# S5 state-space layer and stick-breaking attention layer with paged-cache samples

A Trainium2 kernel in Tile, and a series of changes to it. Each change is traced through the code, then its result is given.

The kernel runs an S5 state-space layer and then an attention layer over 2048 prompt rows and 8 samples, splitting many operands into high and low parts for TensorE. In `phase_b2` a static loop over units scores keys by sigmoid (`score`), turns them into stick-breaking weights by a reversed product scan (`weigh`), transposes them (`back`) and multiplies them by values into the one-bank tile `psO` (`vals`). `gated` then finishes `y` and stores it to `yT`, while the generators `sample_vals` and `out_tiles` are advanced in small steps between units to fill the engines. Tiles rotate through a fixed number of slots per tag, and Tile derives semaphore waits from the tracked accesses. When all slots of a tag are taken, a new tile of it is written only after an earlier tile's last access has released its slot.

## The inputs

The reference program's inputs, by name, type and shape:

~~~text
x_prompt: float32 [1, 2048, 1024]
x_sample: float32 [8, 1, 1024]
c_prompt: float32 [1, 1024]
c_sample: float32 [8, 1024]
state_ssm_re: float32 [1, 8, 64, 64]
state_ssm_im: float32 [1, 8, 64, 64]
cache_k: float32 [160, 128, 16, 64]
cache_v: float32 [160, 128, 16, 64]
page_table: int32 [8, 16]
g_pre_a: float32 [1, 1024]
g_post_a: float32 [1, 1024]
w_mod_a: float32 [1, 1024, 3072]
b_mod_a: float32 [1, 3072]
w_in_a: float32 [1, 1024, 2048]
lam_re: float32 [1, 64, 64]
lam_im: float32 [1, 64, 64]
log_dt: float32 [1, 64]
bmat_re: float32 [1, 64, 64, 16]
bmat_im: float32 [1, 64, 64, 16]
cmat_re: float32 [1, 64, 16, 64]
cmat_im: float32 [1, 64, 16, 64]
d_skip: float32 [1, 1024]
w_glu: float32 [1, 1024, 1024]
b_glu: float32 [1, 1024]
w_out_a: float32 [1, 1024, 1024]
g_kv: float32 [1024]
w_mod_kv: float32 [1024, 2048]
b_mod_kv: float32 [2048]
w_kv: float32 [1024, 2048]
g_pre_b: float32 [1, 1024]
g_post_b: float32 [1, 1024]
w_mod_b: float32 [1, 1024, 3072]
b_mod_b: float32 [1, 3072]
w_in_b: float32 [1, 1024, 2048]
sb_bias: float32 [1, 16]
w_out_b: float32 [1, 1024, 1024]
~~~

## The kernel

This version passes the check below. Parts that the changes do not touch are left out, as marked.

~~~python
from contextlib import ExitStack
import numpy as np
import concourse.bass as bass
import concourse.tile as tile
from concourse import mybir
FT = mybir.dt.float32
FR = mybir.dt.float32r
BF = mybir.dt.bfloat16
I32 = mybir.dt.int32
AF = mybir.ActivationFunctionType
OP = mybir.AluOpType
PSUM = bass.MemoryType.PSUM
DRAM = bass.MemoryType.DRAM
D = 1024
SEQ = 2048
NS = 8
NG = 64
GC = 16
PS = 64
NH = 16
HD = 64
NPG = 16
KT = 8
NGP = NG // 2
CH = 256
NC1 = SEQ + NS
EPS = 1e-6
PW = 196
HS = 4
LAG = 3
GROUPS = ((3, 2), (7, 6), (5, 4), (1,), (0,))
OUT_STEPS = 15
def dram(ap, offset, dims):
    return bass.AP(tensor=ap.tensor, offset=ap.offset + offset, ap=[list(d) for d in dims])
class Kern:
    def __init__(self, tc, ins, outs, scr):
        self.tc, self.nc, self.I, self.O, self.scr = tc, tc.nc, ins, outs, scr
    def mm(self, out, lhsT, rhs, start, stop):
        self.nc.tensor.matmul(out, lhsT, rhs, start=start, stop=stop, skip_group_check=True)
    def tr(self, out, in_):
        n = in_.shape[0]
        b = in_.start_partition()
        self.nc.tensor.transpose(out, in_, self.idf[b:b + n, b:b + n])
    def rsqrt(self, pool, ss, n, m, tag):
        nc = self.nc
        v = pool.tile([128, m], FT, tag=tag + "v", name="rsv")[:n]
        y = pool.tile([128, m], FT, tag=tag + "y", name="rsy")[:n]
        t = pool.tile([128, m], FT, tag=tag + "t", name="rst")[:n]
        nc.vector.tensor_scalar(v, ss, 1.0 / D, EPS, OP.mult, OP.add)
        nc.vector.tensor_scalar(y.bitcast(I32), v.bitcast(I32), -0.5, 1597463007.0, OP.mult, OP.add)
        for _ in range(3):
            nc.vector.scalar_tensor_tensor(t, y, -0.5, y, OP.mult, OP.mult)
            nc.vector.tensor_tensor(t, t, v, OP.mult)
            nc.vector.scalar_tensor_tensor(y, t, 1.5, y, OP.add, OP.mult)
        return y
    def pool(self, ctx, name, bufs=1, side="left"):
        return ctx.enter_context(self.tc.tile_pool(name=name, bufs=bufs, side=side, reuse_waits="tile"))
    def run(self):
        with ExitStack() as ctx:
            tc = self.tc
            self.turns, self.X, self.V, self.Q = {}, {}, {}, {}
            self.cp = ctx.enter_context(tc.tile_pool(name="cp", bufs=1))
            with ExitStack() as c:
                with tc.tile_pool(name="ps", bufs=2, space=PSUM) as self.ps:
                    self.nC = 2
                    self.consts()
                    self.rp = ctx.enter_context(tc.tile_pool(name="rp", bufs=3))
# ... lines 68 to 71 left out
                with tc.tile_pool(name="ps1", bufs=5, space=PSUM, reuse_waits="tile") as self.ps:
# ... lines 73 to 75 left out
            self.ps = ctx.enter_context(tc.tile_pool(name="ps2", bufs=2, space=PSUM, reuse_waits="tile"))
            self.phase_b2()
    def consts(self):
        nc, cp = self.nc, self.cp
        self.idf = cp.tile([128, 128], FT, name="idf")
# ... lines 81 to 83 left out
        sel = cp.tile([128, 32], FT, name="sel")
        sel2 = cp.tile([128, 32], FT, name="sel2")
# ... lines 86 to 89 left out
        self.sel4 = cp.tile([128, 4], FT, name="sel4")
        nc.vector.tensor_reduce(self.sel4, self.idf.rearrange("p (a b) -> p a b", a=4), axis=mybir.AxisListType.X, op=OP.add)
        self.idb = cp.tile([128, 128], BF, name="idb")
        nc.vector.tensor_copy(self.idb, self.idf)
        self.msk = cp.tile([128, 256], BF, name="msk")
# ... lines 95 to 97 left out
        self.zero = cp.tile([128, 1], FT, name="zero")
        nc.vector.memset(self.zero, 0.0)
        self.one = cp.tile([128, 1], FT, name="one")
        nc.vector.memset(self.one, 1.0)
    def psA(self):
        return self.ps.tile([128, 512], FT, tag="A", name="psA")
    def psB(self):
        return self.ps.tile([128, 2, 512], FT, tag="B", name="psB")
    def psC(self):
        return self.ps.tile([128, 512], FT, tag="C", name="psC", bufs=self.nC)
    def psZ(self):
        return self.ps.tile([128, 512], FT, tag="Z", name="psZ", bufs=2)
    def vectors(self, pool):
        nc, I = self.nc, self.I
        rows = pool.tile([112, 128], FT, name="vrows")
# ... lines 113 to 121 left out
        self.vT = self.cp.tile([128, 112], FT, name="vT")
        nc.vector.tensor_copy(self.vT, p[:, :112])
    def silu_c(self, pool):
        nc, I = self.nc, self.I
        c = pool.tile([72, 128], FT, name="crow")
        nc.sync.dma_start(c[0:8], dram(I["c_prompt"], 0, [[128, 8], [1, 128]]))
        nc.sync.dma_start(c[8:72], dram(I["c_sample"], 0, [[128, 64], [1, 128]]))
        sg = pool.tile([72, 128], FT, name="csig")
# ... lines 130 to 134 left out
        self.cT = self.cp.tile([128, KT, 32], FT, name="cT")
        nc.vector.memset(self.cT, 0.0)
        nc.vector.tensor_copy(self.cT[:, :, 0:9], p[:, :72].rearrange("p (n k) -> p k n", k=KT))
    def mod_wide(self, pool, w, c0, width, kparts):
# ... lines 139 to 142 left out
        for q in range(kparts):
            wt = pool.tile([128, step, width], FT, tag="mw", name="mw", bufs=4)
# ... lines 145 to 149 left out
        m = pool.tile([128, width], FT, tag="msb", name="msb")
# ... lines 151 to 156 left out
    def mod_finish(self, p, dst, f0, nf, b_mod, g, one):
        nc = self.nc
        d = dst[:, f0:f0 + nf, :]
        sh = [128, nf, 9]
        nc.vector.tensor_add(d, p, self.vT[:, b_mod + f0:b_mod + f0 + nf, None].to_broadcast(sh))
        if g is not None:
            gg = self.vT[:, g + f0:g + f0 + nf, None].to_broadcast(sh)
            nc.vector.scalar_tensor_tensor(d, d, one, gg, OP.add, OP.mult)
    def mod_tiles(self, kind, n):
        return [self.cp.tile([128, KT, 9], FT, name=f"mod_{kind}{i}") for i in range(n)]
    def mods_later(self, pool, todo):
        nc = self.nc
        jobs = [(j, f) for j in todo for f in range(KT)]
        def load(j, f):
            w, c0 = j[0], j[1]
            ncols = w.shape[-1]
            ts = []
            for q in range(2):
                t = pool.tile([128, 4, 128], FT, tag="mw", name="mw", bufs=3)
                nc.sync.dma_start(t, dram(w, q * 512 * ncols + c0 + f * 128, [[ncols, 128], [128 * ncols, 4], [1, 128]]))
                ts.append(t)
            return ts
        def finish(m, j, f):
# ... lines 180 to 183 left out
            if gd is not None and f % 4 == 3:
# ... lines 185 to 187 left out
                r = self.rp.tile([128, 512], FT, tag="wraw", name="mrow")[:9]
# ... lines 189 to 192 left out
        for i, (j, f) in enumerate(jobs):
# ... lines 194 to 200 left out
            m = pool.tile([128, 128], FT, tag="msb", name="msb", bufs=2)
# ... lines 202 to 208 left out
    def s5_params(self, pool, pool2):
        nc, I, cp = self.nc, self.I, self.cp
        V = nc.vector
        n = [0]
        def t(shape=(128, NGP), dt=FT):
            n[0] += 1
            return pool.tile(list(shape), dt, name=f"s5t{n[0]}", tag=f"s5t{n[0]}")
# ... lines 216 to 220 left out
        raw = [pool.tile([32, 2048], FT, tag="s5raw", name="s5raw", bufs=4) for _ in range(4)]
# ... lines 222 to 228 left out
        for a in range(4):
            st = pool.tile([128, 128], FT, tag="s5h", name="s5h", bufs=4)
# ... lines 231 to 233 left out
        self.dcol = self.s5c.tile([64, NGP], FT, name="dcol")
# ... lines 235 to 243 left out
        MAGIC = 12582912.0
        def rnd(x, scale):
            k = t()
            V.tensor_scalar(k, x, scale, MAGIC, OP.mult, OP.add)
            V.tensor_scalar(k, k, MAGIC, None, OP.subtract)
            return k
# ... lines 250 to 295 left out
        W = t((128, 2, NGP))
        V.tensor_mul(W[:, 1], d1, sg)
        V.tensor_mul(W[:, 0], d2, sg)
        self.aP1 = self.s5c.tile([128, 2, NGP], FT, name="aP1")
# ... lines 300 to 317 left out
        PP = pool2.tile([128, NGP, PW], FT, name="PP")
# ... lines 319 to 395 left out
        self.h0S = self.s5c.tile([128, NS, NG], FT, name="h0S")
# ... lines 397 to 400 left out
        self.esamp = self.s5c.tile([128, 2, NGP, NS], FT, name="esamp")
        self.fin = self.s5c.tile([128, 2, NGP], FT, name="fin")
    def kpad_zero(self, pool):
        nc = self.nc
        zz = pool.tile([128, 112], FT, name="zz")
        nc.gpsimd.memset(zz, 0.0)
        self.kpad = self.scr("kpad", [NG, GC, 15, GC])
        nc.sync.dma_start(dram(self.kpad, 0, [[8 * 240, 128], [240, 8], [1, 112]]), zz[:, None, :].to_broadcast([128, 8, 112]))
    def s5_prep(self, gp):
        nc, sp = self.nc, self.sp
        V, G = nc.vector, nc.gpsimd
        tile_ = lambda shape, tag, bufs=1, dt=FT: sp.tile(shape, dt, tag=tag, name=tag, bufs=bufs)
        P = tile_([128, PW], "P", 3)
        nc.sync.dma_start(P, self.pd[:, gp])
        apr, api = P[:, 0:9], P[:, 9:18]
        C = P[:, 50:82].rearrange("p (r o) -> p r o", r=2)
        B = P[:, 18:50].rearrange("p (r c) -> p r c", r=2)
        w = P[:, 82:114].rearrange("p (r n) -> p r n", r=2)
        vr, vi = P[:, 114:130], P[:, 130:146]
        EP = tile_([128, 2, 8, 16], "EP")
# ... lines 421 to 443 left out
    def s5_mats(self, gp, P, EP, tab, F9):
        nc, sp = self.nc, self.sp
        V, G = nc.vector, nc.gpsimd
        tile_ = lambda shape, tag, bufs=1, dt=FT: sp.tile(shape, dt, tag=tag, name=tag, bufs=bufs)
# ... lines 448 to 458 left out
        T = tile_([128, 2, 128], "T", 2)
# ... lines 460 to 466 left out
    def s5_first(self, gp, P, wE, T, tab, F9):
        nc, sp = self.nc, self.sp
        V, G = nc.vector, nc.gpsimd
        tile_ = lambda shape, tag, bufs=1, dt=FT: sp.tile(shape, dt, tag=tag, name=tag, bufs=bufs)
        U = tile_([128, 2, 272], "U", 3)
# ... lines 472 to 496 left out
        S = tile_([128, 2, 272], "S", 2)
# ... lines 498 to 507 left out
    def s5_second(self, gp, T, U, F9, S):
        nc, sp = self.nc, self.sp
        yg = sp.tile([128, 2, 272], FT, tag="yg", name="yg", bufs=2)
# ... lines 511 to 519 left out
    def s5_states(self, pool):
# ... lines 521 to 523 left out
        ft = pool.tile([64, 128], FT, name="ft")
# ... lines 525 to 527 left out
        h0T = pool.tile([128, 2, NS, NGP], FT, name="h0T")
        for ri, nm in enumerate(("state_ssm_re", "state_ssm_im")):
            st = pool.tile([128, 2, 128], FT, tag="sst", name="s5h")
# ... lines 531 to 537 left out
        q1, q2 = pool.tile([128, NS, NGP], FT, name="q1"), pool.tile([128, NS, NGP], FT, name="q2")
        ar, ai = a[:, 0, None, :].to_broadcast(sh), a[:, 1, None, :].to_broadcast(sh)
        for ri, nm in enumerate(("s_ssm_re", "s_ssm_im")):
# ... lines 541 to 547 left out
            st = pool.tile([128, 2, 128], FT, tag="sst", name="sst")
            nc.scalar.activation(st, p[:, :256].rearrange("p (a b) -> p a b", a=2), AF.Copy)
            nc.sync.dma_start(dram(O[nm], 0, [[128, 128], [16384, 2], [1, 128]]), st)
    def split_w(self, pool, w, ncols, c0, width):
        nc = self.nc
        hi = pool.tile([128, KT, width], FR, tag="wh", name="wh", bufs=2)
        lo = pool.tile([128, KT, width], FR, tag="wl", name="wl", bufs=2)
        for q in range(2):
            raw = self.rp.tile([128, 4, width], FT, tag="wraw", name="wraw")
# ... lines 557 to 561 left out
    def fm(self, out, whi, wlo, cb, cols):
        n = 3 * KT
        i = 0
        for k in range(KT):
            for a, b in ((whi, 0), (whi, 1), (wlo, 0)):
                self.mm(out, a[:, k], self.h_part(cb, b, k, cols), i == 0, i == n - 1)
                i += 1
    def x_block(self, xp, xr, cb):
        nc, I = self.nc, self.I
        xt = []
        ss = xp.tile([128, 4], FT, tag="ss", name="ss", bufs=2)
        for i in range(4):
            j, H = 2 * cb + i // 2, i % 2
            x = xr.tile([128, D], FT, tag="x", name="x", bufs=4)
            nc.sync.dma_start(x, dram(I["x_prompt"], (H * 1024 + j) * D, [[8 * D, 128], [1, D]]))
            jk = xp.tile([128, D], BF, tag="h", name="jk", bufs=2)
# ... lines 578 to 583 left out
    def h_block(self, xp, cb, xt, sc, sh, ks):
        nc = self.nc
        for k in ks:
# ... lines 587 to 590 left out
            h = xp.tile([128, 512], FT, tag="h", name="h", bufs=2)
# ... lines 592 to 597 left out
    def h_part(self, cb, part, k, cols):
        t = self.h[cb][part]
        return t[k // 2][:, k % 2, cols] if cb < 2 else t[:, k, cols]
    def phase_a1(self):
# ... lines 602 to 609 left out
        with ExitStack() as c1:
            self.s5c = self.pool(c1, "s5c", side="right")
            self.dmask = self.s5c.tile([64, 16], FT, name="dmask")
# ... lines 613 to 616 left out
            self.h = [[[self.wr["w0"].tile([128, 2, 512], FR, tag=next(slots), name=f"h{cb}{g}") for _ in range(4)]
                       for g in "hl"] for cb in range(2)]
            W = lambda slot: self.split_w(wp, I["w_in_a"], 2 * D, slot * 128, 128)
            with ExitStack() as c2:
# ... lines 621 to 645 left out
                self.h += [[h23.tile([128, KT, n], FR, name=f"h{cb}{g}") for g in "hl"] for cb, n in ((2, 512), (3, 520))]
# ... lines 647 to 651 left out
                xs = xp.tile([128, D], FT, tag="x", name="xs", bufs=4)[:8]
# ... lines 653 to 661 left out
    def linear_u(self, ep, slot, w, cb):
        nc = self.nc
        fb = slot % 8
        for c0, n in (((0, 512),) if cb < 3 else ((0, 256), (256, 264))):
            p = self.psA()[:, :n]
            self.fm(p, w[0], w[1], cb, slice(c0, c0 + n))
            u = ep.tile([128, 512], FT, tag="u", name="u")
# ... lines 669 to 681 left out
    def linears(self, wp, ep, w):
        I = self.I
        W = lambda slot: self.split_w(wp, I["w_in_a"], 2 * D, slot * 128, 128)
# ... lines 685 to 731 left out
    def sample_cols(self, pool, xs, sc, sh, hhi, hlo, cols, extra=None):
        nc = self.nc
        ss = pool.tile([8, 1], FT, tag="sss", name="sss")
        nc.scalar.activation(self.rp.tile([128, D], BF, tag="wraw", name="jk")[:8], xs, AF.Square, accum_out=ss)
# ... lines 736 to 741 left out
        for s_, b_, hi, lo in ([(sc, sh, hhi, hlo)] + ([extra] if extra else [])):
            t = pool.tile([128, KT, 8], FT, tag="sct", name="sct")
# ... lines 744 to 747 left out
    def slots(self, slot):
        return [f"{slot}{g}{k}" for k in range(KT) for g in "hl"]
    def stage_w(self, slot, w, ncols, c0):
        nc = self.nc
        his, los = [], []
        for k in range(KT):
            his.append(self.wr[slot].tile([128, D], FR, tag=f"{slot}h{k}", name=f"{slot}h{k}"))
            los.append(self.wr[slot].tile([128, D], FR, tag=f"{slot}l{k}", name=f"{slot}l{k}"))
        self.W[slot] = his, los
        def load():
            for k in range(KT):
                for a in range(2):
                    raw = self.rp.tile([128, 512], FT, tag="wraw", name="wraw")
# ... lines 761 to 766 left out
    def load_w(self, *a):
        for _ in self.stage_w(*a):
            pass
    def fm_r(self, out, whi, wlo, c, hhi, hlo):
        n = 3 * KT
        i = 0
        for k in range(KT):
            for a, b in ((whi, hhi), (whi, hlo), (wlo, hhi)):
                self.mm(out, a[k][:, c], b[:, k], i == 0, i == n - 1)
                i += 1
    def tm_r(self, out, M, hhi, hlo, cols, whi, wlo):
        n = 3 * KT
        i = 0
        for k in range(KT):
            for a, b in ((hhi, whi), (hhi, wlo), (hlo, whi)):
                for h in range(2):
                    self.mm(out[h][:M], a[:, k, cols], b[k][:, h * 512:h * 512 + 512], i == 0, i == n - 1)
                i += 1
    def out_proj(self, xpool, M, yhi, ylo, cols, whi, wlo, x, G, dst):
# ... lines 786 to 790 left out
        ss = xpool.tile([128, 2], FT, tag="ss", name="ss")[:M]
        for h in range(2):
            jk = xpool.tile([128, 512], BF, tag="jk", name="jk")[:M]
# ... lines 794 to 796 left out
        for h in range(2):
            c = slice(h * 512, h * 512 + 512)
            xo = xpool.tile([128, 512], FT, tag="xo", name="xo")[:M]
# ... lines 800 to 802 left out
    def phase_a2(self, outer):
        nc, tc, I = self.nc, self.tc, self.I
        with ExitStack() as c2:
# ... lines 806 to 819 left out
            Ga = xp.tile([128, D], FT, name="Ga")
            nc.sync.dma_start(Ga, dram(self.gD, 0, [[0, 128], [1, D]]))
            bg = self.vo["b_glu"]
            def gate_in(H, jj):
                n = 264 if (H, jj) == (0, 0) else 256
                hi = gp.tile([128, KT, 264], FR, tag="ghi", name="ghi")
                lo = gp.tile([128, KT, 264], FR, tag="glo", name="glo")
                ts = []
                for k in range(KT):
                    t = gp.tile([128, 264], FT, tag="yg", name="yg", bufs=8)
# ... lines 830 to 837 left out
            for c, (H, jj) in enumerate(todo):
                n = 264 if c == 0 else 256
                yhi = yp.tile([128, KT, 264], FR, tag="yhi", name="yhi")
                ylo = yp.tile([128, KT, 264], FR, tag="ylo", name="ylo")
                hi, lo, ts = g
                for f in range(KT):
                    z = yp.tile([128, 264], FT, tag="z", name="z", bufs=2)
# ... lines 845 to 847 left out
                    sg = yp.tile([128, 264], FT, tag="sg", name="sg")[:, :n]
# ... lines 849 to 864 left out
                for q in range(2):
                    off = (H * 1024 + 2 * jj + q) * D
                    rows = [[8 * D, 128], [1, D]]
                    x = xp.tile([128, D], FT, tag="x", name="x", bufs=2)
# ... lines 869 to 875 left out
                if c == 0:
                    x, gs = (xp.tile([128, D], FT, tag="x", name="xs", bufs=2) for _ in range(2))
# ... lines 878 to 880 left out
    def load_cols(self, t, src, k, H, jj):
        nc = self.nc
        nc.sync.dma_start(t[:, 0:256].rearrange("p (q n) -> p q n", q=2),
                          dram(src, k * 128 * NC1 + 2 * jj * 256 + H * 128, [[NC1, 128], [256, 2], [1, 128]]))
        if (H, jj) == (0, 0):
            nc.sync.dma_start(t[:, 256:264], src[k * 128:k * 128 + 128, SEQ:NC1])
    def norm_rows(self, t):
        nc, xp = self.nc, self.xp
        xt = []
        ss = xp.tile([128, 2], FT, tag="ss", name="ss")
        for i in range(2):
            x = xp.tile([128, D], FT, tag="x", name="x", bufs=2)
            nc.sync.dma_start(x, self.x1[t * 256 + i * 128:t * 256 + i * 128 + 128])
            nc.scalar.activation(self.rp.tile([128, D], BF, tag="wraw", name="jk"), x, AF.Square, accum_out=ss[:, i:i + 1])
# ... lines 895 to 899 left out
    def norm_again(self, t):
        xt = [self.xp.tile([128, 4, 256], FT, tag="x", name="xn", bufs=2) for _ in range(2)]
        for a in range(2):
            self.nc.sync.dma_start(xt[a], dram(self.xnT, a * 512 * SEQ + t * 256, [[SEQ, 128], [128 * SEQ, 4], [1, 256]]))
        return xt
    def norm_cols(self, t, xt, mods, keep=None, kept=False):
        nc, xp, hp = self.nc, self.xp, self.hp
        sc, sh = mods
        hi, lo = (hp[t % 2].tile([128, KT, 264], FR, tag=f"{g}{t % 2}", name=f"{g}{t % 2}") for g in ("hi", "lo"))
        def go():
            for k in range(KT):
# ... lines 911 to 916 left out
                if keep:
                    o = keep.tile([128, 512], FT, tag="v", name="xn")[:, :256]
                    nc.scalar.activation(o, p, AF.Copy)
                    nc.sync.dma_start(self.xnT[k * 128:k * 128 + 128, t * 256:t * 256 + 256], o)
                h = xp.tile([128, 256], FT, tag="h", name="h", bufs=2)
# ... lines 922 to 925 left out
            if t == 1:
                xs = xp.tile([128, D], FT, tag="x", name="xs", bufs=2)[:8]
# ... lines 928 to 931 left out
    def phase_b1(self):
# ... lines 933 to 938 left out
        with ExitStack() as c:
# ... lines 940 to 945 left out
            def fm_block(f, n, h, w):
                p = self.psA()[:, :n]
                self.fm_r(p, *w, slice(f * 128, f * 128 + 128), *h)
                return p
            def parts_out(o, dst, f, t):
                for g in range(2):
                    if dst is self.kT:
                        d = dram(dst, (2 * f + g) * 128 * SEQ + t * 256, [[SEQ, HD], [HD * SEQ, 2], [1, 256]])
                    else:
                        d = dram(dst, (f * HD * 4 + g) * SEQ + t * 256, [[4 * SEQ, HD], [2 * SEQ, 2], [1, 256]])
                    nc.sync.dma_start(d, o[g * HD:g * HD + HD].bitcast(FT))
            def q_block(f, t, n, h):
                p = fm_block(f, n, h, self.W["w0"])
                o = op.tile([128, 2, 256], FR, tag="kq", name="kq")
                nc.scalar.activation(o[:, 0], p[:, :256], AF.Copy)
                nc.vector.tensor_sub(o[:, 1], p[:, :256], o[:, 0].bitcast(FT))
                parts_out(o, self.qT, f, t)
                if t == 1:
                    nc.vector.tensor_copy(scol[:, f], p[:, 256:264])
            def z_block(f, t, n, h):
                p = fm_block(f, n, h, self.W["w1"])
                z = op.tile([128, 264], FT, tag="kf", name="z")[:, :n]
                nc.scalar.activation(z, p, AF.Sigmoid)
                nc.vector.tensor_mul(z, z, p)
                nc.sync.dma_start(self.zbT[f * 128:f * 128 + 128, t * 256:t * 256 + 256], z[:, :256])
                if t == 1:
                    nc.sync.dma_start(self.zbT[f * 128:f * 128 + 128, SEQ:NC1], z[:, 256:264])
            def k_rows(f, t, kf):
                p = self.psC()
                for i in range(2):
                    self.tr(p[:, i * 128:i * 128 + 128], kf[:, i * 128:i * 128 + 128])
                pk = op.tile([128, 512], FT, tag="v", name="pk")[:, :256].rearrange("p (i f) -> p i f", i=2)
                nc.scalar.activation(pk, p[:, :256].rearrange("p (i f) -> p i f", i=2), AF.Copy)
                nc.sync.dma_start(dram(O["p_k"], t * 256 * D + f * 128, [[D, 128], [128 * D, 2], [1, 128]]), pk)
            late = []
            def k_block(f, t, n, h):
                p = fm_block(f, n, h, self.W["w0"])
                kf = op.tile([128, 264], FT, tag="kf", name="kf")
                nc.scalar.activation(kf[:, :n], p, AF.Copy)
                o = op.tile([128, 2, 256], FR, tag="kq", name="kq")
# ... lines 986 to 993 left out
            def v_block(i, t, h):
                M = 128 if i < 2 else 8
                p = [self.psA(), self.psA()]
                self.tm_r(p, M, *h, slice(i * 128, i * 128 + M), *self.W["w1"])
                for a in range(2):
                    v = op.tile([128, 512], FT, tag="v", name="v")[:M]
# ... lines 1000 to 1003 left out
            def sample_rows(dst):
                for half in range(2):
                    ps = self.psC()
                    for fi in range(4):
                        self.tr(ps[:8, fi * 128:fi * 128 + 128], scol[:, half * 4 + fi])
                    qo = op.tile([128, 512], FT, tag="v", name="qo")
                    nc.scalar.activation(qo[:8], ps[:8], AF.Copy)
                    nc.sync.dma_start(dram(dst, half * 512, [[D, 8], [1, 512]]), qo[:8])
            scol = hp1.tile([128, KT, 8], FT, name="scol")
# ... lines 1013 to 1018 left out
            def more():
                done[0] += 1
                while done[1] < total * done[0] // (13 * 16):
                    done[1] += 1
                    next(units, None)
# ... lines 1024 to 1069 left out
    def sample_setup(self):
        nc, I, cp = self.nc, self.I, self.cp
        self.pt = cp.tile([1, NS * NPG], I32, name="pt")
# ... lines 1073 to 1075 left out
        self.sbias = cp.tile([128, NH], FT, name="sbias")
        nc.sync.dma_start(self.sbias, dram(I["sb_bias"], 0, [[0, 128], [1, NH]]))
        self.scolb = cp.tile([128, 1], FT, name="scolb")
        nc.sync.dma_start(self.scolb, dram(I["sb_bias"], 0, [[0, 8], [1, 16], [1, 1]]))
        self.wsD = self.scr("wsD", [NS, 128, NPG * NH])
    def page(self, dst, cache, s, pg, c0, width):
        nc = self.nc
        ld, (r,) = nc.values_load_multi_w_load_instructions(
            self.pt[:, s * NPG + pg:s * NPG + pg + 1], engines=[mybir.EngineType.SP], min_val=0, max_val=self.npages - 1)
        if len(self.page_dmas) >= 8:
            info = mybir.DependencyInfo(mybir.DependencyClass.NoSync, mybir.DependencyReason.SCHED_ONLY)
            for i in ld:
                self.tc.add_manual_dep(i.ins, self.page_dmas[-8], info, reason="registers")
        d = nc.sync.dma_start(dst, cache[bass.ds(r, 1)].rearrange("a p h d -> (a p) (h d)")[:, c0:c0 + width])
        self.page_dmas.append(d.ins.name)
    def sample_keys(self, sp):
        nc, I = self.nc, self.I
        chain = iter(())
        for s in range(NS):
            zs = sp.tile([128, NPG, NH], FT, tag="zs", name="zs", bufs=2)
            for a in range(2):
                qb = sp.tile([128, 512], FT, tag="qb", name="qb")
                nc.sync.dma_start(qb, dram(self.qs, s * D + a * 512, [[0, 128], [1, 512]]))
                for pg in range(NPG):
                    kp = sp.tile([128, 512], FT, tag="kp", name="kp", bufs=3)
# ... lines 1101 to 1110 left out
    def sample_weights(self, sp, s, zs):
# ... lines 1112 to 1115 left out
        sg = sp.tile([128, 2, 128], FT, tag="sg", name="sg")
        nc.scalar.activation(sg, p[:, :256].rearrange("p (a t) -> p a t", a=2), AF.Sigmoid, scale=0.125, bias=self.scolb)
        c = sp.tile([128, 2, 129], FT, tag="c", name="c")
# ... lines 1119 to 1127 left out
        E = sp.tile([1, 24, NH], FT, tag="E", name="E")
        nc.vector.memset(E, 1.0)
        nc.vector.tensor_copy(E[:, 0:15].rearrange("p g h -> p (g h)"), p[:1, 16:256])
        for st in (1, 2, 4, 8):
            nc.vector.tensor_mul(E[:, 0:16], E[:, 0:16], E[:, st:16 + st])
        yield
        p = self.psC()
        for a in range(2):
            self.mm(p[:, a:a + 1], E[:, a * 8:a * 8 + 8].rearrange("p g h -> p (g h)"), self.one[:1], True, True)
        Ec = sp.tile([128, 2], FT, tag="Ec", name="Ec")
        nc.vector.tensor_copy(Ec, p[:, :2])
        for a in range(2):
            nc.vector.scalar_tensor_tensor(sg[:, a], c[:, a, 1:129], Ec[:, a:a + 1], sg[:, a], OP.mult, OP.mult)
        yield
        p = self.psC()
        for a in range(2):
            self.tr(p[:, a * 128:a * 128 + 128], sg[:, a])
        ws = sp.tile([128, NPG, NH], FT, tag="zs", name="ws", bufs=2)
        nc.scalar.activation(ws.rearrange("p g h -> p (g h)"), p[:, :256], AF.Copy)
        nc.sync.dma_start(self.wsD[s], ws.rearrange("p g h -> p (g h)"))
        yield
    def sample_vals(self, sp):
        nc, I = self.nc, self.I
        for r in range(2):
            W = sp.tile([128, 4, NPG * NH + 16], FT, tag="W", name="W")
            nc.gpsimd.memset(W[:, :, NPG * NH:], 0.0)
            nc.sync.dma_start(W[:, :, :NPG * NH], dram(self.wsD, r * 4 * 128 * 256, [[256, 128], [128 * 256, 4], [1, 256]]))
            for half in range(2):
                zb = sp.tile([128, 4, 4], FT, tag="zbs", name="zbs")
                nc.sync.dma_start(zb, dram(self.zbT, half * 512 * NC1 + SEQ + r * 4, [[NC1, 128], [128 * NC1, 4], [1, 4]]))
                p = self.psA()
                for pg in range(NPG):
                    vps = []
                    for s in range(4):
                        vp = sp.tile([128, 512], FT, tag="vp", name="vp", bufs=8)
                        self.page(vp, I["cache_v"], r * 4 + s, pg, half * 512, 512)
                        vps.append(vp)
                    for s in range(4):
                        self.mm(p[s * 32:s * 32 + 32], W[:, s, pg * 16:pg * 16 + 32], vps[s], pg == 0, pg == NPG - 1)
                    yield
                m = self.rp.tile([128, 8, HD], FT, tag="wraw", name="m")
                nc.vector.tensor_mul(m, p.rearrange("p (h d) -> p h d", h=8),
                                     self.sel[:, half * 8:half * 8 + 8, None].to_broadcast([128, 8, HD]))
                mf = m.rearrange("p h d -> p (h d)")
                p = self.psC()
                for k in range(4):
                    self.mm(p[:, k * 4:k * 4 + 4], mf[:, k * 128:k * 128 + 128], self.sel4, True, True)
                ys = sp.tile([128, 2, 16], FR, tag="ys", name="ys")
                nc.vector.tensor_mul(zb, zb, p[:, :16].rearrange("p (k s) -> p k s", k=4))
# ... lines 1177 to 1182 left out
    def rot(self, kind, shape, dt=FR):
        first, n = {"X": (0, 6), "V": (6, 3), "Q": (9, 2), "s": (11, 4), "y": (15, 1), "o": (0, 4)}[kind]
        i = self.turns.get(kind, 0)
        self.turns[kind] = i + 1
        return self.wr["w0"].tile(shape, dt, tag=self.slots("w0")[first + i % n], name=kind)
    def load_x(self, hp, half, width):
        for h in (2 * hp, 2 * hp + 1):
            t = self.rot("X", [128, 1024])
            self.nc.sync.dma_start(t[:, :width].bitcast(FT),
                                   dram(self.kT, h * 128 * SEQ + half * 1024, [[SEQ, 128], [1, width]]))
            self.X[h, half] = t
    def load_v(self, hp, half, width):
        t = self.rot("V", [128, 8, 128], FT)
        self.nc.sync.dma_start(t[:, :width // 128], dram(self.O["p_v"], half * 1024 * D + hp * 128,
                                                         [[D, 128], [128 * D, width // 128], [1, 128]]))
        self.V[hp, half] = t
    def load_q(self, hp, m):
        t = self.rot("Q", [128, 4, 256])
        for b in range(2):
            self.nc.sync.dma_start(t[b * HD:b * HD + HD].bitcast(FT),
                                   dram(self.qT, hp * HD * 4 * SEQ + m * 256, [[4 * SEQ, HD], [SEQ, 4], [1, 256]]))
        for a in range(2):
            self.Q[2 * hp + a, m] = (t[:, a], t[:, 2 + a])
    def plan_b2(self):
        us, jobs, qs, starts = [], [], {}, []
        for g in GROUPS:
            starts.append(len(us))
            for hp in range(NH // 2):
                for half in ((1, 0) if g[0] >= 4 else (0,)):
                    i0 = len(us)
                    for m in g:
                        for h in (2 * hp, 2 * hp + 1):
                            for par in ((None,) if half == m // 4 and m % 4 < 2 else range(2)):
                                qs.setdefault((hp, m), [len(us), 0])[1] = len(us)
                                us.append((hp, m, half, h, par, min((2 * m + (par is None or par) + 1) * 128 - half * 1024, 1024)))
                    jobs.append((hp, half, max(u[5] for u in us[i0:]), i0, len(us) - 1))
        return us, jobs, list(qs.items()), starts
    def phase_b2(self):
        nc, tc, I, O = self.nc, self.tc, self.I, self.O
        self.yT = self.scr("yT", [2, D, NC1])
        X, V, Q = self.X, self.V, self.Q
        us, jobs, qs, starts = self.plan_b2()
        NU = len(us)
        with ExitStack() as c:
            rows = self.pool(c, "b3r", side="right")
            ap = self.pool(c, "b2a", side="right")
            c2 = c.enter_context(ExitStack())
            sp = self.pool(c2, "b2s", side="right")
            def score(u):
                hp, m, half, h, par, n = u
# ... lines 1233 to 1235 left out
                cc = ap.tile([128, 1028], FT, tag="cc", name="cc", bufs=3)
                bias = self.sbias[:, h:h + 1]
                if par is None:
                    for a in range(2):
                        q = slice(a * 128, a * 128 + 128)
                        L = n if a else n - 128
                        zz = self.psZ()[:, :n]
                        self.mm(zz, qq[:, q], x[:, :n], True, False)
                        self.mm(zz, ql[:, q], x[:, :n], False, False)
                        self.mm(zz[:, L - 128:n], self.idb, self.msk[:, :n - L + 128], False, True)
                        nc.scalar.activation(s[:, a * 512:a * 512 + n], zz, AF.Sigmoid, scale=0.125, bias=bias)
                    N = 2 * n + 2
                    nc.gpsimd.memset(cc[:, n:N:n + 1], 1.0)
                    nc.gpsimd.tensor_scalar(v3(cc, n, 0), s3(s, n), -1.0, 1.0, OP.mult, OP.add)
                    return s, cc
# ... lines 1251 to 1265 left out
            def weigh(u, s, cc):
                hp, m, half, h, par, n = u
                own = n - n // 128 * 3 // 8 * 128
                if par is None:
                    for a in range(2):
                        rev = cc[:, a * (n + 1):a * (n + 1) + n][:, ::-1]
                        nc.vector.tensor_tensor_scan(rev, rev, zero.to_broadcast([128, n]), 1.0, OP.mult, OP.add)
                    w, v = s3(s, n), v3(cc, n, 1)
                    if half:
                        for a in range(2):
                            carry[h, m, a] = ap.tile([128, 1], FT, tag="car", name="car", bufs=12)
                            nc.vector.tensor_copy(carry[h, m, a], cc[:, a * (n + 1):a * (n + 1) + 1])
                    nc.vector.tensor_mul(w[:, :, :own], w[:, :, :own], v[:, :, :own])
                    if own < n:
                        nc.gpsimd.tensor_mul(w[:, :, own:], w[:, :, own:], v[:, :, own:])
                    return
                first = half or m < 4
                rev = cc[:, 0:n + 1][:, ::-1]
                nc.vector.tensor_tensor_scan(rev, rev, zero.to_broadcast([128, n + 1]),
                                             1.0 if first else carry.pop((h, m, par)), OP.mult, OP.add)
                if half:
                    carry[h, m, par] = ap.tile([128, 1], FT, tag="car", name="car", bufs=12)
                    nc.vector.tensor_copy(carry[h, m, par], cc[:, 0:1])
                nc.vector.tensor_mul(s[:, :own], s[:, :own], cc[:, 1:own + 1])
                if own < n:
                    nc.gpsimd.tensor_mul(s[:, own:n], s[:, own:n], cc[:, own + 1:n + 1])
            def back(u, s):
                hp, m, half, h, par, n = u
                if not par:
                    wT[h] = ap.tile([128, 8, 256], FT, tag="wT", name="wT", bufs=3)
                for a in ((0, 1) if par is None else (par,)):
                    nn = n - 128 if par is None and a == 0 else n
                    so = 512 * a if par is None else 0
                    for b in range(0, nn // 128, 4):
                        nb = min(4, nn // 128 - b)
                        p = self.psC()
                        for i in range(nb):
                            self.tr(p[:, i * 128:i * 128 + 128], s[:, so + (b + i) * 128:so + (b + i) * 128 + 128])
                        nc.scalar.activation(wT[h][:, b:b + nb, a * 128:a * 128 + 128],
                                             p[:, :nb * 128].rearrange("p (b q) -> p b q", b=nb), AF.Copy)
                if late:
                    late.pop()()
                if par != 0 and h % 2:
                    wt = wT[h - 1], wT[h]
                    late.append(lambda: vals(u, wt))
            def vals(u, wt):
                hp, m, half, h, par, n = u
                top = m >= 4 and half == 0
                new = not top and (hp, m // 2) not in o_
                if (hp, m // 2) not in o_:
                    o_.clear()
                    o_[hp, m // 2] = self.ps.tile([128, 512], FT, tag="O", name="psO", bufs=1)
                c1 = m % 2 * 256
                o = o_[hp, m // 2][:, c1:c1 + 256]
                v = V[hp, half]
                nk = n // 128
                for kt in range(nk):
                    c0 = 128 if kt == nk - 1 and (half or m < 4) else 0
                    for g in range(2):
                        self.mm(o[g * 64:g * 64 + 64, c0:], v[:, kt, g * 64:g * 64 + 64], wt[g][:, kt, c0:],
                                kt == 0 and new, half == 0 and kt == nk - 1)
                if half == 0:
                    y = self.rot("y", [128, 4, 256])[:, 0:2]
                    zb = zbs.pop((hp, m))
                    nc.vector.tensor_mul(zb, zb, o)
                    nc.scalar.activation(y[:, 0], zb, AF.Copy)
                    rest.append(lambda: gated(hp, m, zb, y))
            def gated(hp, m, zb, y):
                nc.vector.tensor_sub(y[:, 1], zb, y[:, 0].bitcast(FT))
                nc.sync.dma_start(dram(self.yT, hp * 128 * NC1 + m * 256, [[NC1, 128], [D * NC1, 2], [1, 256]]), y.bitcast(FT))
            def loads(i):
                while nx[0] < len(jobs):
                    hp, half, width, first, last = jobs[nx[0]]
                    if nx[0] >= 3 and jobs[nx[0] - 3][4] >= i or first > i + 24:
                        break
                    nx[0] += 1
                    self.load_x(hp, half, width)
                while nq[0] < len(qs):
                    (hp, m), (first, last) = qs[nq[0]]
                    if nq[0] >= 2 and qs[nq[0] - 2][1][1] >= i or first > i + 16:
                        break
                    nq[0] += 1
                    self.load_q(hp, m)
                while nv[0] < len(jobs):
                    hp, half, width, first, last = jobs[nv[0]]
                    if nv[0] >= 3 and jobs[nv[0] - 3][4] + LAG + 2 >= i or first > i + 20:
                        break
                    nv[0] += 1
                    self.load_v(hp, half, width)
            def flush(*gens):
                for g in gens:
                    for _ in g:
                        pass
            zero = self.ps.tile([128, 512], FT, tag="zero", name="zero", bufs=1)[:, 0:1]
            nc.vector.memset(zero, 0.0)
            carry, wT, o_, late, zbs, rest = {}, {}, {}, [], {}, []
            nx, nv, nq = [1], [1], [2]
            samples = self.sample_vals(sp)
            wload = self.stage_w("w1", I["w_out_b"], D, 0)
            first = {v[0]: k for k, v in qs}
            pend, scored = [], None
            ready, outs, left = [], iter(()), 0
            gi = -1
            sw = starts[2]
            for i, u in enumerate(us):
                hp, m, half, h, par, n = u
                if i in starts:
                    gi += 1
                    if gi >= 2:
                        left = sum(v[5] * (2 if v[4] is None else 1) for v, k in zip(us, range(NU))
                                   if starts[gi] <= k < (starts + [NU])[gi + 1])
                if i in first:
                    t = zbs[first[i]] = rows.tile([128, 256], FT, tag="zb", name="zb", bufs=4)
                    nc.sync.dma_start(t, self.zbT[hp * 128:hp * 128 + 128, m * 256:m * 256 + 256])
                s, cc = score(u)
                pend.append((u, s))
                loads(i + 1)
                if scored:
                    weigh(*scored)
                scored = u, s, cc
                if rest:
                    rest.pop()()
                if gi < 2:
                    if i * 64 // (sw - 8) < (i + 1) * 64 // (sw - 8):
                        next(samples, None)
                    if i % 8 == 5:
                        next(wload, None)
                    if i == sw - 1:
                        flush(samples, wload)
                        c2.close()
                        xp = self.pool(c, "b3x", side="right")
                        self.Gb = xp.tile([128, D], FT, name="Gb")
                        nc.sync.dma_start(self.Gb, dram(self.gD, 9 * D, [[0, 128], [1, D]]))
                        tiles = [16] + [2 * mm + a for mm in GROUPS[0] for a in range(2)]
                        outs, steps = self.out_tiles(rows, xp, tiles), OUT_STEPS * len(tiles)
                else:
                    if i == starts[gi] + 8:
                        t = [2 * mm + a for mm in GROUPS[gi - 1] for a in range(2)]
                        tiles.extend(t)
                        steps += OUT_STEPS * len(t)
                    cols = n * (2 if par is None else 1)
                    k = -(-steps * cols // left)
                    left -= cols
                    for _ in range(min(k, steps)):
                        next(outs, None)
                        steps -= 1
                if len(pend) > LAG:
                    back(*pend.pop(0))
            weigh(*scored)
            for x in pend:
                back(*x)
            late.pop()()
            for x in rest:
                x()
            tiles.extend(2 * GROUPS[-1][0] + a for a in range(2))
            tiles.append(None)
            flush(outs)
    def out_tiles(self, rows, xp, tiles):
        late = None
        while True:
            if not tiles:
                yield
                continue
            t = tiles.pop(0)
            if t is None:
                break
            M = 128 if t < 16 else 8
            y = [xp.tile([128, KT, M], FR, tag=f"o{a}{M}", name=f"o{a}{M}") for a in range(2)]
            for a in range(2):
                self.nc.sync.dma_start(y[a].bitcast(FT), dram(self.yT, a * D * NC1 + t * 128, [[NC1, 128], [128 * NC1, KT], [1, M]]))
            x = xp.tile([128, D], FT, tag="x", name="x", bufs=2)[:M]
            self.nc.sync.dma_start(x, self.x1[t * 128:t * 128 + M])
            G = self.Gb
            if M == 8:
                G = xp.tile([128, D], FT, tag="x", name="x", bufs=2)
                self.nc.sync.dma_start(G[:8], self.gD[1, 1:9])
            yield
            if late:
                next(late)
            yield
            if late:
                next(late, None)
            yield
            p = [self.psA(), self.psA()]
            whi, wlo = self.W["w1"]
            i = 0
            for k in range(KT):
                for a, b in ((0, whi), (0, wlo), (1, whi)):
                    for h in range(2):
                        self.mm(p[h][:M], y[a][:, k], b[k][:, h * 512:h * 512 + 512], i < 2, i >= 46)
                        i += 1
                    if i % 4 == 0 and i < 48:
                        yield
            late = self.out_end(rows, t, M, p, x, G)
            yield
        for _ in late:
            pass
    def out_end(self, rows, t, M, p, x, G):
        nc = self.nc
        dst = dram(self.O["y_prompt"], t * 128 * D, [[D, 128], [1, D]]) if M == 128 else dram(self.O["y_sample"], 0, [[D, 8], [1, D]])
        ss = rows.tile([128, 2], FT, tag="ss", name="ss")[:M]
        for h in range(2):
            jk = self.rp.tile([128, 512], BF, tag="wraw", name="jk")[:M]
            nc.scalar.activation(jk, p[h][:M], AF.Square, accum_out=ss[:, h:h + 1])
        yield
        nc.vector.tensor_add(ss[:, 0:1], ss[:, 0:1], ss[:, 1:2])
        rs = self.rsqrt(rows, ss[:, 0:1], M, 1, "rs")
        for h in range(2):
            c = slice(h * 512, h * 512 + 512)
            xo = self.rp.tile([128, 512], FT, tag="wraw", name="xo")[:M]
            nc.vector.scalar_tensor_tensor(xo, p[h][:M], rs, G[:M, c], OP.mult, OP.mult)
            nc.gpsimd.tensor_add(x[:, c], x[:, c], xo)
        nc.sync.dma_start(dst, x)
_INS = ['x_prompt', 'x_sample', 'c_prompt', 'c_sample', 'state_ssm_re', 'state_ssm_im', 'cache_k', 'cache_v',
# ... lines 1480 to 1482 left out
_OUTS = [('y_prompt', (1, SEQ, D)), ('y_sample', (NS, 1, D)), ('p_ssm_re', (1, 1, NG, PS)),
         ('p_ssm_im', (1, 1, NG, PS)), ('p_k', (1, SEQ, NH, HD)), ('p_v', (1, SEQ, NH, HD)),
         ('s_ssm_re', (1, NS, NG, PS)), ('s_ssm_im', (1, NS, NG, PS)), ('s_k', (NS, 1, NH, HD)),
         ('s_v', (NS, 1, NH, HD))]
def kernel(**inputs):
    import concourse.bacc as _bacc
# ... lines 1489 to 1491 left out
    for name in _INS:
        a = np.ascontiguousarray(inputs[name])
        arrays[f"in_{name}"] = a
        ins[name] = nc.dram_tensor(f"in_{name}", a.shape, mybir.dt.from_np(a.dtype), kind="ExternalInput").ap()
    for name, shape in _OUTS:
        outs[name] = nc.dram_tensor(f"out_{name}", shape, FT, kind="ExternalOutput").ap()
    with tile.TileContext(nc) as tc:
        def scr(name, shape, dt=FT):
            return tc.dram_tile(shape, dt, name=name)
# ... lines 1501 to 1504 left out
~~~

## The check

Each version is built for the chip and then run in the instruction-level simulator with its race detector on. The run must end, and the outputs must be finite and agree with the reference within bounds. A version can fail by a data race (a PSUM bank conflict among them), a semaphore race, a deadlock, NaN or inf, wrong values, a read of memory that it has not written, or a refusal by the build. The simulator fills memory that was never written with NaN and refuses most reads of bytes that still belong to an earlier tile. Tile gives a tile its slot at its first write; tiles of one tag take their slots in the order in which the code first writes them, while other ready work may be reordered; a deadlock over slots is found when the kernel is built.

## Change 1, to the kernel above

~~~diff
--- before.py
+++ after.py
@@ -32,6 +32,21 @@
 OUT_STEPS = 15
 def dram(ap, offset, dims):
     return bass.AP(tensor=ap.tensor, offset=ap.offset + offset, ap=[list(d) for d in dims])
+class Ordered:
+    def __init__(self, tc, engine):
+        self.tc, self.engine = tc, engine
+    def __getattr__(self, name):
+        f = getattr(self.engine, name)
+        def call(*a, **k):
+            return self.tc.keep_in_program_order(f(*a, **k))
+        return call
+class OrderedCore:
+    def __init__(self, tc, nc):
+        self.nc = nc
+        for n in ("tensor","scalar","gpsimd"):
+            setattr(self, n, Ordered(tc, getattr(nc, n)))
+    def __getattr__(self, name):
+        return getattr(self.nc, name)
 class Kern:
     def __init__(self, tc, ins, outs, scr):
         self.tc, self.nc, self.I, self.O, self.scr = tc, tc.nc, ins, outs, scr
@@ -1156,14 +1171,17 @@
                 zb = sp.tile([128, 4, 4], FT, tag="zbs", name="zbs")
                 nc.sync.dma_start(zb, dram(self.zbT, half * 512 * NC1 + SEQ + r * 4, [[NC1, 128], [128 * NC1, 4], [1, 4]]))
                 p = self.psA()
-                for pg in range(NPG):
-                    vps = []
-                    for s in range(4):
-                        vp = sp.tile([128, 512], FT, tag="vp", name="vp", bufs=8)
-                        self.page(vp, I["cache_v"], r * 4 + s, pg, half * 512, 512)
-                        vps.append(vp)
-                    for s in range(4):
-                        self.mm(p[s * 32:s * 32 + 32], W[:, s, pg * 16:pg * 16 + 32], vps[s], pg == 0, pg == NPG - 1)
+                ahead = []
+                for pg in range(NPG + 1):
+                    if pg < NPG:
+                        vps = [sp.tile([128, 512], FT, tag="vp", name="vp", bufs=8) for _ in range(4)]
+                        for i in range(4):
+                            self.page(vps[i], I["cache_v"], r * 4 + i, pg, half * 512, 512)
+                        ahead.append(vps)
+                    if pg:
+                        vps = ahead.pop(0)
+                        for i in range(4):
+                            self.mm(p[i * 32:i * 32 + 32], W[:, i, (pg - 1) * 16:(pg + 1) * 16], vps[i], pg == 1, pg == NPG)
                     yield
                 m = self.rp.tile([128, 8, HD], FT, tag="wraw", name="m")
                 nc.vector.tensor_mul(m, p.rearrange("p (h d) -> p h d", h=8),
@@ -1218,7 +1236,8 @@
                     jobs.append((hp, half, max(u[5] for u in us[i0:]), i0, len(us) - 1))
         return us, jobs, list(qs.items()), starts
     def phase_b2(self):
-        nc, tc, I, O = self.nc, self.tc, self.I, self.O
+        nc = self.nc = OrderedCore(self.tc, self.nc)
+        I, O = self.I, self.O
         self.yT = self.scr("yT", [2, D, NC1])
         X, V, Q = self.X, self.V, self.Q
         us, jobs, qs, starts = self.plan_b2()
@@ -1386,7 +1405,7 @@
                 if rest:
                     rest.pop()()
                 if gi < 2:
-                    if i * 64 // (sw - 8) < (i + 1) * 64 // (sw - 8):
+                    if i * 72 // (sw - 8) < (i + 1) * 72 // (sw - 8):
                         next(samples, None)
                     if i % 8 == 5:
                         next(wload, None)
~~~

The change sends phase_b2's tensor, scalar and gpsimd instructions through `keep_in_program_order`, issues `sample_vals`' page loads one page ahead of their matmuls, and paces `samples` at 72 instead of 64. Two things are to be checked: whether no in-order engine waits for a slot that only its own later instruction frees, and whether the eight `vp` slots hold both pages until their matmuls have read them.

`LAG = 3` leaves three units in `pend` after the loop: the second of head pair 6 and both of pair 7. `rest` holds `gated` of pair 5, and the drain writes `y` of pairs 6 and 7 on scalar ahead of `for x in rest:`. The entry `"y": (15, 1)` gives one slot, so scalar stands at pair 6's write. Pair 5's `tensor_sub` and `dma_start` release it. They run on vector and sync, which `("tensor","scalar","gpsimd")` does not list, and read only `zb` and `y` of pair 5. Pairs 6 and 7 follow in turn. In the loop `cc` has three slots and `weigh` reads it one step after `score`; `wT` has three and `vals` reads its pair at the next `back`. In `out_end` each `xo` is read by the gpsimd add on the next line, before any later `wraw` tile. In none of these places does a kept engine wait on its own later instruction.

For `vp` the code asks `bufs=8`. Trip `pg` loads four tiles of page `pg`, then multiplies the four of page `pg - 1`, so 4 + 4 are live. Page `pg + 1` is first written after those matmuls. Trip 16 loads nothing and multiplies page 15, so both pages always fit.

Verdict: it passes the check.

Result: the version passed the check.

## Change 2, on top of change 1

~~~diff
--- before.py
+++ after.py
@@ -43,7 +43,7 @@
 class OrderedCore:
     def __init__(self, tc, nc):
         self.nc = nc
-        for n in ("tensor","scalar","gpsimd"):
+        for n in ("vector","scalar"):
             setattr(self, n, Ordered(tc, getattr(nc, n)))
     def __getattr__(self, name):
         return getattr(self.nc, name)
~~~

The change makes the vector and scalar engines, instead of tensor, scalar and gpsimd, keep program order in phase_b2. Two things are to be checked: whether in the closing drain each `gated` that frees the `y` slot can run before the vector instructions that depend on the next `y` write's scalar successors, and whether the `wraw` slots free up without tensor and gpsimd order.

The last group has m = 0, so each head pair gives two units, and `LAG = 3` leaves pair 6's second and both of pair 7 in `pend`. The final loop step ran `vals` for pair 5: its `y` holds the only slot of `"y": (15, 1)`, and its `gated` waits in `rest`. The drain issues pair 6's `nc.scalar.activation(y[:, 0], zb, AF.Copy)`, then pair 7's scalar copies into `wT[15]`, then pair 7's `nc.vector.tensor_mul(zb, zb, o)`. Only afterwards does `for x in rest:` issue pair 5's `tensor_sub` and store.

Scalar stands at pair 6's `y`: one slot, none free. Pair 5's store frees it, after pair 5's `tensor_sub`. Vector, kept in order, must first issue pair 7's `tensor_mul`, which needs `o` from matmuls reading `wT[15]`. Those copies stand behind pair 6's `y` on scalar. The circle is closed.

In `wraw`, each `xo` is read on the next line, and lifting tensor and gpsimd order only removes constraints. That place holds, but later `out_end` vector work queues behind the circle.

Verdict: it deadlocks.

Result: the version deadlocked.

~~~text
DeadlockException: Deadlock detected!
Tile x_39994 (needed by I-39995, InstDMACopy from kernel.py::1456) is waiting for a slot of tag 'x' (without tag= or offset=, a tile's tag is its name) of pool 'b3x' (bufs=2); all of that tag's slots are held by x_39635, x_39911.
Tile y_39882 (needed by I-39884, InstActivation from kernel.py::41) is waiting for a slot of tag 'w0l7' of pool 'wr0' (bufs=1); all of that tag's slots are held by y_39855.
If the tiles on a line above must be live at the same time, raise bufs= for their tag or give some of them another tag.
  line 1517, in kernel: with tile.TileContext(nc) as tc:
~~~

## Change 3, on top of change 1

~~~diff
--- before.py
+++ after.py
@@ -43,7 +43,7 @@
 class OrderedCore:
     def __init__(self, tc, nc):
         self.nc = nc
-        for n in ("tensor","scalar","gpsimd"):
+        for n in ("scalar","gpsimd"):
             setattr(self, n, Ordered(tc, getattr(nc, n)))
     def __getattr__(self, name):
         return getattr(self.nc, name)
@@ -1236,8 +1236,7 @@
                     jobs.append((hp, half, max(u[5] for u in us[i0:]), i0, len(us) - 1))
         return us, jobs, list(qs.items()), starts
     def phase_b2(self):
-        nc = self.nc = OrderedCore(self.tc, self.nc)
-        I, O = self.I, self.O
+        nc, tc, I, O = self.nc, self.tc, self.I, self.O
         self.yT = self.scr("yT", [2, D, NC1])
         X, V, Q = self.X, self.V, self.Q
         us, jobs, qs, starts = self.plan_b2()
~~~

The change takes tensor out of the `OrderedCore` list and lets phase_b2 use the plain `nc` again, keeping the page lookahead and the pace of 72. Two things are to be checked: whether the lookahead in `sample_vals` gets and frees its eight `vp` slots without program order, and whether the matmuls into `psO` still accumulate in the order that their start flags assume.

`phase_b2` binds `nc` to `self.nc` again, so `OrderedCore` is never constructed, and tracked dependencies, slots and the manual edges in `page` order the work. `vp` has `bufs=8`, four per page, and tiles of one tag are first written in code order. Page `pg + 1` needs the slots of page `pg - 1`, whose matmuls read only `W`, tiles already loaded and `p`. None of these waits for page `pg + 1`, so the slots come free without any program order.

`psO` is `[128, 512]` in fp32, one 2 KiB bank, with `bufs=1`. Its start is `kt == 0 and new`, true only for the first `vals` of each `psO` tile. The two `g` matmuls cover partitions 0-63 and 64-127, so that start clears the written-bits of the whole bank. The other `m` then overwrites on clear bits, and for `m >= 4` the half 0 visits accumulate. Tile keeps any two accesses to one bank of a tile in traced order, so no matmul passes the start. A new `psO` waits for the last `nc.vector.tensor_mul(zb, zb, o)`.

Verdict: it passes the check.

Result: the version passed the check.

## Change 4, to the kernel above

~~~diff
--- before.py
+++ after.py
@@ -1311,7 +1311,6 @@
             def vals(u, wt):
                 hp, m, half, h, par, n = u
                 top = m >= 4 and half == 0
-                new = not top and (hp, m // 2) not in o_
                 if (hp, m // 2) not in o_:
                     o_.clear()
                     o_[hp, m // 2] = self.ps.tile([128, 512], FT, tag="O", name="psO", bufs=1)
@@ -1323,7 +1322,7 @@
                     c0 = 128 if kt == nk - 1 and (half or m < 4) else 0
                     for g in range(2):
                         self.mm(o[g * 64:g * 64 + 64, c0:], v[:, kt, g * 64:g * 64 + 64], wt[g][:, kt, c0:],
-                                kt == 0 and new, half == 0 and kt == nk - 1)
+                                kt == 0 and not top, half == 0 and kt == nk - 1)
                 if half == 0:
                     y = self.rot("y", [128, 4, 256])[:, 0:2]
                     zb = zbs.pop((hp, m))
@@ -1415,20 +1414,13 @@
             for x in pend:
                 back(*x)
             late.pop()()
-            for x in rest:
-                x()
+            rest.pop()()
             tiles.extend(2 * GROUPS[-1][0] + a for a in range(2))
-            tiles.append(None)
             flush(outs)
     def out_tiles(self, rows, xp, tiles):
         late = None
-        while True:
-            if not tiles:
-                yield
-                continue
+        while tiles:
             t = tiles.pop(0)
-            if t is None:
-                break
             M = 128 if t < 16 else 8
             y = [xp.tile([128, KT, M], FR, tag=f"o{a}{M}", name=f"o{a}{M}") for a in range(2)]
             for a in range(2):
~~~

The change derives the `psO` start flag from `kt` and `top` alone, runs one `rest` entry after the loop, and ends `out_tiles` when `tiles` is empty. Two things are to be checked: whether a start for one `m` leaves intact the written-bits that the other `m` in that bank still needs, and whether `rest` holds exactly one `gated` at that point.

For the group `(7, 6)`, `vals` runs half 1 of m = 7 (columns 256-511), half 1 of m = 6 (columns 0-255), then half 0 of each. With `kt == 0 and not top`, m = 6 starts too. By the Trainium skill's page "PSUM — Partial Sum Buffer" a start clears the written-bits of the whole bank on its quadrants, m = 7's columns included. Half 0 of m = 7 has no start, finds clear bits and overwrites its half 1 sum. This is a real fault, but its values are finite and stop nothing before the final comparison.

`LAG = 3` leaves three units in `pend`. The last loop step put `gated` of head pair 5 into `rest`, the drained `back` calls add pair 6, and `late.pop()()` adds pair 7. `rest.pop()()` runs pair 7 alone. Pairs 5 and 6 never store their `yT` rows for m = 0, in either part. `flush(outs)` then loads tile 0: two of its eight 128-row blocks are unwritten memory, a quarter of the load, and the NaN is met there.

Verdict: it produces NaN or inf.

Result: the version produced NaN or inf.

~~~text
NonfiniteError: yT_24043 has 32768 nan elements, 25%
~~~

## Change 5, on top of change 1

~~~diff
--- before.py
+++ after.py
@@ -43,7 +43,7 @@
 class OrderedCore:
     def __init__(self, tc, nc):
         self.nc = nc
-        for n in ("tensor","scalar","gpsimd"):
+        for n in ("tensor", "vector", "scalar", "gpsimd"):
             setattr(self, n, Ordered(tc, getattr(nc, n)))
     def __getattr__(self, name):
         return getattr(self.nc, name)
@@ -1183,7 +1183,7 @@
                         for i in range(4):
                             self.mm(p[i * 32:i * 32 + 32], W[:, i, (pg - 1) * 16:(pg + 1) * 16], vps[i], pg == 1, pg == NPG)
                     yield
-                m = self.rp.tile([128, 8, HD], FT, tag="wraw", name="m")
+                m = sp.tile([128, 8, HD], FT, tag="m", name="m")
                 nc.vector.tensor_mul(m, p.rearrange("p (h d) -> p h d", h=8),
                                      self.sel[:, half * 8:half * 8 + 8, None].to_broadcast([128, 8, HD]))
                 mf = m.rearrange("p h d -> p (h d)")
@@ -1402,8 +1402,8 @@
                 if scored:
                     weigh(*scored)
                 scored = u, s, cc
-                if rest:
-                    rest.pop()()
+                while rest:
+                    rest.pop(0)()
                 if gi < 2:
                     if i * 72 // (sw - 8) < (i + 1) * 72 // (sw - 8):
                         next(samples, None)
@@ -1433,9 +1433,11 @@
             weigh(*scored)
             for x in pend:
                 back(*x)
+                while rest:
+                    rest.pop(0)()
             late.pop()()
-            for x in rest:
-                x()
+            while rest:
+                rest.pop(0)()
             tiles.extend(2 * GROUPS[-1][0] + a for a in range(2))
             tiles.append(None)
             flush(outs)
@@ -1463,9 +1465,11 @@
                 next(late)
             yield
             if late:
-                next(late, None)
+                next(late)
             yield
             p = [self.psA(), self.psA()]
+            if late:
+                next(late, None)
             whi, wlo = self.W["w1"]
             i = 0
             for k in range(KT):
@@ -1475,25 +1479,28 @@
                         i += 1
                     if i % 4 == 0 and i < 48:
                         yield
-            late = self.out_end(rows, t, M, p, x, G)
+            late = self.out_end(xp, t, M, p, x, G)
             yield
         for _ in late:
             pass
-    def out_end(self, rows, t, M, p, x, G):
+    def out_end(self, xp, t, M, p, x, G):
         nc = self.nc
         dst = dram(self.O["y_prompt"], t * 128 * D, [[D, 128], [1, D]]) if M == 128 else dram(self.O["y_sample"], 0, [[D, 8], [1, D]])
-        ss = rows.tile([128, 2], FT, tag="ss", name="ss")[:M]
+        ss = xp.tile([128, 2], FT, tag="ss", name="ss")[:M]
         for h in range(2):
-            jk = self.rp.tile([128, 512], BF, tag="wraw", name="jk")[:M]
+            jk = xp.tile([128, 512], BF, tag="jk", name="jk")[:M]
             nc.scalar.activation(jk, p[h][:M], AF.Square, accum_out=ss[:, h:h + 1])
         yield
         nc.vector.tensor_add(ss[:, 0:1], ss[:, 0:1], ss[:, 1:2])
-        rs = self.rsqrt(rows, ss[:, 0:1], M, 1, "rs")
+        rs = self.rsqrt(xp, ss[:, 0:1], M, 1, "rs")
+        xo = xp.tile([128, D], FT, tag="xo", name="xo")[:M]
         for h in range(2):
             c = slice(h * 512, h * 512 + 512)
-            xo = self.rp.tile([128, 512], FT, tag="wraw", name="xo")[:M]
-            nc.vector.scalar_tensor_tensor(xo, p[h][:M], rs, G[:M, c], OP.mult, OP.mult)
-            nc.gpsimd.tensor_add(x[:, c], x[:, c], xo)
+            nc.vector.scalar_tensor_tensor(xo[:, c], p[h][:M], rs, G[:M, c], OP.mult, OP.mult)
+        yield
+        for h in range(2):
+            c = slice(h * 512, h * 512 + 512)
+            nc.gpsimd.tensor_add(x[:, c], x[:, c], xo[:, c])
         nc.sync.dma_start(dst, x)
 _INS = ['x_prompt', 'x_sample', 'c_prompt', 'c_sample', 'state_ssm_re', 'state_ssm_im', 'cache_k', 'cache_v',
         'page_table', 'g_pre_a', 'g_post_a', 'w_mod_a', 'b_mod_a', 'w_in_a', 'lam_re', 'lam_im', 'log_dt',
~~~

The change keeps vector in program order too, empties `rest` after each drained `back`, moves `m`, `jk` and `xo` out of `wraw`, and splits `out_end` into three segments. Two things are to be checked: whether each `gated` frees the `y` slot ahead of all work queued behind the next `y` write, and whether `out_tiles` runs all three segments of `out_end` for every tile.

All four compute engines now keep program order, so a slot is safe when the instructions that release it stand before the next write of its tag. `y` has one slot. In the loop each step empties `rest` before its `back`. At loop exit `rest` holds `gated` of head pair 5, and the three drained units are pair 6's second and both of pair 7. The first `back` issues no `vals`; the new `while rest:` then issues pair 5's `tensor_sub` and store. The second `back` writes `y` of pair 6, and its `gated` follows before pair 7's last `back` copies into `wT`. `late.pop()()` writes pair 7's `y` last. Each release therefore precedes the next write and all work behind it.

`out_end` has two yields, hence three segments: squares, scaled `xo`, and adds with the store. `out_tiles` calls `next(late)`, `next(late)` and, after `psA`, `next(late, None)`, so all three run before `late` is rebound. `for _ in late:` runs all three for the last tile. `xo`, with one slot, is written in segment two and read in segment three, ahead of the next tile's segment two.

Verdict: it passes the check.

Result: the version passed the check.

## Change 6, on top of change 5

~~~diff
--- before.py
+++ after.py
@@ -1402,10 +1402,10 @@
                 if scored:
                     weigh(*scored)
                 scored = u, s, cc
-                while rest:
-                    rest.pop(0)()
+                if rest:
+                    rest.pop()()
                 if gi < 2:
-                    if i * 72 // (sw - 8) < (i + 1) * 72 // (sw - 8):
+                    if i * 64 // (sw - 8) < (i + 1) * 64 // (sw - 8):
                         next(samples, None)
                     if i % 8 == 5:
                         next(wload, None)
~~~

The change runs at most one `rest` entry per loop step, taken from the end, and paces `samples` at 64 instead of 72. Two things are to be checked: whether `rest` never holds more than one `gated` when the loop reaches it, so that `y` is freed in time, and whether `flush` finishes the remaining `sample_vals` steps before `c2.close()` releases `sp`.

Each loop step tests `rest` before it calls `back`, and `back` holds a single `late.pop()()`. One `vals` appends at most one `gated`, so `rest` goes from empty to one entry and is emptied in the next step, ahead of that step's `back`. With one entry `rest.pop()` and `rest.pop(0)` take the same one. The next `y` write comes from a later `vals`, so pair by pair the `tensor_sub` and store stand before it in program order. After the loop the entry left over is met by `while rest:` following the first drained `back`, which issues no `vals`.

The first two groups have 64 and 128 units, so `sw` is 192 and `sw - 8` is 184. Pace 64 gives 192 * 64 // 184 = 66 calls of `next(samples, None)`, while the four halves of `sample_vals` hold 4 * 17 = 68 printed yields. At `i == sw - 1`, `flush(samples, wload)` iterates each generator to its end, and `c2.close()` is the line after it. Every use of `sp` is thus issued before the pool is released.

Verdict: it passes the check.

Result: the version passed the check.

## Change 7, on top of change 5

~~~diff
--- before.py
+++ after.py
@@ -1465,11 +1465,9 @@
                 next(late)
             yield
             if late:
-                next(late)
+                next(late, None)
             yield
             p = [self.psA(), self.psA()]
-            if late:
-                next(late, None)
             whi, wlo = self.W["w1"]
             i = 0
             for k in range(KT):
~~~

The change gives the second `next` on `late` a default and removes the third, which followed the `psA` allocation in `out_tiles`. Two things are to be checked: whether every segment of `out_end`, up to `nc.sync.dma_start(dst, x)`, runs before `late` is rebound to the next tile, and whether the previous tile's reads of `p` are issued before the new `psA` pair is written.

`out_end` contains two `yield` lines and so three segments: the squares; `rsqrt` with the two `scalar_tensor_tensor` into `xo`; then the two `nc.gpsimd.tensor_add` and `nc.sync.dma_start(dst, x)`. After the diff `out_tiles` advances `late` by `next(late)` and `next(late, None)`. The second call stops at the second `yield`, and the default changes nothing since the generator has not ended. At the end of the tile `late = self.out_end(xp, t, M, p, x, G)` replaces it, and the third segment is dropped.

The reads of `p` are in segments one and two, both issued before `p = [self.psA(), self.psA()]`, so the new pair takes its two slots behind them. That place holds.

Only `for _ in late:` after the loop runs an `out_end` generator to its end, and it sees the last tile, t = 1. The sample tile, taken first, and 15 of the 16 prompt tiles are never stored. Their rows of `y_sample` and `y_prompt` stay unwritten memory, which the simulator fills with NaN.

Verdict: it produces NaN or inf.

Result: the version produced NaN or inf.

~~~text
output 0 (1, 2048, 1024): relative error nan (under 2e-2 is asked for); farthest at (0, 0, 0): nan for -3.1670212745666504; 1966080 of 2097152 elements are not finite
output 1 (8, 1, 1024): relative error nan (under 2e-2 is asked for); farthest at (0, 0, 0): nan for 3.5179901123046875; 8192 of 8192 elements are not finite
output 2 (1, 1, 64, 64): relative error 2.197e-06 (under 2e-2 is asked for); farthest at (0, 0, 0, 52): -0.036846935749053955 for -0.03684620186686516
output 3 (1, 1, 64, 64): relative error 2.120e-06 (under 2e-2 is asked for); farthest at (0, 0, 19, 22): -0.016117142513394356 for -0.016117852181196213
output 4 (1, 2048, 16, 64): relative error 1.028e-06 (under 2e-2 is asked for); farthest at (0, 559, 0, 29): -0.9465926885604858 for -0.9466005563735962
[cut]
~~~

## Change 8, on top of change 5

~~~diff
--- before.py
+++ after.py
@@ -1465,11 +1465,9 @@
                 next(late)
             yield
             if late:
-                next(late)
+                next(late, None)
             yield
             p = [self.psA(), self.psA()]
-            if late:
-                next(late, None)
             whi, wlo = self.W["w1"]
             i = 0
             for k in range(KT):
@@ -1493,14 +1491,11 @@
         yield
         nc.vector.tensor_add(ss[:, 0:1], ss[:, 0:1], ss[:, 1:2])
         rs = self.rsqrt(xp, ss[:, 0:1], M, 1, "rs")
-        xo = xp.tile([128, D], FT, tag="xo", name="xo")[:M]
         for h in range(2):
             c = slice(h * 512, h * 512 + 512)
-            nc.vector.scalar_tensor_tensor(xo[:, c], p[h][:M], rs, G[:M, c], OP.mult, OP.mult)
-        yield
-        for h in range(2):
-            c = slice(h * 512, h * 512 + 512)
-            nc.gpsimd.tensor_add(x[:, c], x[:, c], xo[:, c])
+            xo = xp.tile([128, 512], FT, tag="xo", name="xo")[:M]
+            nc.vector.scalar_tensor_tensor(xo, p[h][:M], rs, G[:M, c], OP.mult, OP.mult)
+            nc.gpsimd.tensor_add(x[:, c], x[:, c], xo)
         nc.sync.dma_start(dst, x)
 _INS = ['x_prompt', 'x_sample', 'c_prompt', 'c_sample', 'state_ssm_re', 'state_ssm_im', 'cache_k', 'cache_v',
         'page_table', 'g_pre_a', 'g_post_a', 'w_mod_a', 'b_mod_a', 'w_in_a', 'lam_re', 'lam_im', 'log_dt',
~~~

The change advances `late` twice per tile instead of three times and merges the last two segments of `out_end`, with a half-width `xo` per half. Two things are to be checked: whether two calls of `next` carry `out_end` through its store for every tile, and whether the second half's `xo` can take its slot after the first half's `gpsimd.tensor_add` under program order.

`out_end` now has one `yield` and two segments. The first `next(late)` issues the two squares; `next(late, None)` issues `rsqrt`, both halves and `nc.sync.dma_start(dst, x)`, then meets the generator's end, which the default absorbs. Both calls stand before `late` is rebound, and also before `p = [self.psA(), self.psA()]`, so every read of the old pair precedes the new one. After the last tile `for _ in late:` runs both segments. Each of the 17 tiles is stored.

`xo` is `[128, 512]` with one slot in `xp`. In half 0 vector writes it and `nc.gpsimd.tensor_add(x[:, c], x[:, c], xo)` on the next line reads it. Half 1's `scalar_tensor_tensor` on vector waits for that add. The add waits for `xo`, for earlier gpsimd work and for the load of `x`; that load is on sync, which is not kept in order, and its slot is free or comes from an earlier tile's `out_end`. Nothing the add needs stands behind half 1's vector write, so the slot is released and the second half proceeds.

Verdict: it passes the check.

Result: the version passed the check.
